# Reordering of deferred work in the step scheduler and in the last layer's gate epilogue (weight-split emission, deferred column output, staggered add / square / gain)

A Trainium2 kernel in Tile, reviewed for correctness before it was run.

## The reference

~~~python
import jax, jax.numpy as jnp
from jax import lax
import numpy as np
D_MODEL = 2048
BATCH = 1
SEQ = 256
DEPTH = 2
PLE_DIM = 256
D_FF = 4 * D_MODEL
EPS = 1e-6
NEG = -1e30
FORCE_BONUS = 1e6
LRU_WIDTH = D_MODEL // 2
LRU_HEADS = 16
LRU_HEAD_DIM = LRU_WIDTH // LRU_HEADS
CONV_WIDTH = 4
LRU_C = 8.0
POOL_WIDTH = D_MODEL // 2
POOL_WINDOWS = (2, 4, 8, 16)
POOL_GROUPS = len(POOL_WINDOWS)
POOL_GROUP_DIM = POOL_WIDTH // POOL_GROUPS
AB_IN = 2 * LRU_WIDTH + POOL_WIDTH
AB_MIX = LRU_WIDTH + POOL_WIDTH
N_HEADS = 16
HEAD_DIM = D_MODEL // N_HEADS
N_KV = 4
HPG = N_HEADS // N_KV
KV_WIDTH = N_KV * HEAD_DIM
CMP_LEN = 32
CMP_STRIDE = 16
CMP_HIDDEN = 512
SEL_LEN = 64
SEL_TOPN = 16
WINDOW = 512
N_BRANCH = 3
Q_BLOCK = 32
C_MIX = N_HEADS * HEAD_DIM
C_IN = C_MIX + 6 * KV_WIDTH + N_BRANCH * N_HEADS
N_EVEN = (DEPTH + 1) // 2
N_ODD = DEPTH // 2
kernel_name = 'hybrid_rglru_pool_nsa'
def rmsnorm(x, g):
    xf = x.astype(jnp.float32)
    y = xf * lax.rsqrt(jnp.mean(xf * xf, axis=-1, keepdims=True) + EPS)
    return (y * g.astype(jnp.float32)).astype(x.dtype)
def alibi_slopes():
    h = jnp.arange(1, N_HEADS + 1, dtype=jnp.float32)
    return jnp.exp2(-8.0 * h / N_HEADS).reshape(N_KV, HPG)
def causal_conv(x, w, b):
    S = x.shape[1]
    xp = jnp.pad(x, ((0, 0), (CONV_WIDTH - 1, 0), (0, 0)))
    out = b
    for k in range(CONV_WIDTH):
        out = out + xp[:, k:k + S] * w[k]
    return out
def _lin_combine(c1, c2):
    a1, b1 = c1
    a2, b2 = c2
    return a1 * a2, a2 * b1 + b2
def rg_lru(x, w_r, b_r, w_i, b_i, lam):
    B, S, W = x.shape
    xf = x.astype(jnp.float32)
    xh = xf.reshape(B, S, LRU_HEADS, LRU_HEAD_DIM)
    r = jax.nn.sigmoid(jnp.einsum('bshi,hij->bshj', xh, w_r.astype(jnp.float32)).reshape(B, S, W) + b_r.astype(jnp.float32))
    i = jax.nn.sigmoid(jnp.einsum('bshi,hij->bshj', xh, w_i.astype(jnp.float32)).reshape(B, S, W) + b_i.astype(jnp.float32))
    log_a = -LRU_C * r * jax.nn.softplus(-lam.astype(jnp.float32))
    a = jnp.exp(log_a)
    bvals = jnp.sqrt(-jnp.expm1(2.0 * log_a)) * (i * xf)
    _, h = lax.associative_scan(_lin_combine, (a, bvals), axis=1)
    return h.astype(x.dtype)
def pool_mixer(u, w, scale):
    B, S, _ = u.shape
    ug = u.astype(jnp.float32).reshape(B, S, POOL_GROUPS, POOL_GROUP_DIM)
    cs = jnp.cumsum(ug, axis=1)
    t = jnp.arange(S)
    outs = []
    for g, win in enumerate(POOL_WINDOWS):
        c = cs[:, :, g]
        prev = jnp.pad(c, ((0, 0), (win, 0), (0, 0)))[:, :S]
        cnt = jnp.minimum(t + 1, win).astype(jnp.float32)[None, :, None]
        outs.append((c - prev) / cnt - ug[:, :, g])
    d = jnp.stack(outs, axis=2)
    y = jnp.einsum('bsgi,gij->bsgj', d, w.astype(jnp.float32)).reshape(B, S, POOL_WIDTH)
    return (y * scale.astype(jnp.float32)).astype(u.dtype)
def ab_mixer(hn, w_in, conv_w, conv_b, w_r, b_r, w_i, b_i, lam, pool_w, pool_scale, w_out):
    z = hn @ w_in
    xr, gate, u = jnp.split(z, [LRU_WIDTH, 2 * LRU_WIDTH], axis=-1)
    xr = causal_conv(xr, conv_w, conv_b)
    y_lru = rg_lru(xr, w_r, b_r, w_i, b_i, lam) * jax.nn.gelu(gate)
    y_pool = pool_mixer(u, pool_w, pool_scale)
    return jnp.concatenate([y_lru, y_pool], axis=-1) @ w_out
def compress(kv, pos, w1, w2):
    S = kv.shape[1]
    n_cmp = (S - CMP_LEN) // CMP_STRIDE + 1
    idx = jnp.arange(n_cmp)[:, None] * CMP_STRIDE + jnp.arange(CMP_LEN)[None, :]
    blocks = kv[:, idx] + pos[None, None, :, None, :]
    hid = jax.nn.gelu(jnp.einsum('bnlgd,ldf->bngf', blocks, w1))
    return jnp.einsum('bngf,fd->bngd', hid, w2)
def nsa_mixer(hn, w_in, pos_k, w1_k, w2_k, pos_v, w1_v, w2_v, w_out):
    B, S, _ = hn.shape
    z = hn @ w_in
    splits = np.cumsum([C_MIX] + [KV_WIDTH] * 6).tolist()
    q, kc, vc, ks, vs, kw, vw, gl = jnp.split(z, splits, axis=-1)
    q = q.reshape(B, S, N_KV, HPG, HEAD_DIM) * (HEAD_DIM ** -0.5)
    kv_shape = (B, S, N_KV, HEAD_DIM)
    kc, vc, ks, vs, kw, vw = [a.reshape(kv_shape) for a in (kc, vc, ks, vs, kw, vw)]
    gates = jax.nn.sigmoid(gl.astype(jnp.float32)).reshape(B, S, N_BRANCH, N_KV, HPG)
    k_cmp = compress(kc, pos_k, w1_k, w2_k).astype(jnp.float32)
    v_cmp = compress(vc, pos_v, w1_v, w2_v).astype(jnp.float32)
    n_cmp = k_cmp.shape[1]
    n_sel = S // SEL_LEN
    top_n = min(SEL_TOPN, n_sel)
    cmp_start = jnp.arange(n_cmp) * CMP_STRIDE
    cmp_end = cmp_start + CMP_LEN - 1
    sel_start = jnp.arange(n_sel) * SEL_LEN
    ov = ((cmp_start[:, None] < sel_start[None, :] + SEL_LEN) & (cmp_start[:, None] + CMP_LEN > sel_start[None, :])).astype(jnp.float32)
    ks_blocks = ks.reshape(B, n_sel, SEL_LEN, N_KV, HEAD_DIM).transpose(0, 3, 1, 2, 4)
    vs_blocks = vs.reshape(B, n_sel, SEL_LEN, N_KV, HEAD_DIM).transpose(0, 3, 1, 2, 4)
    kw_pad = jnp.pad(kw, ((0, 0), (WINDOW, 0), (0, 0), (0, 0)))
    vw_pad = jnp.pad(vw, ((0, 0), (WINDOW, 0), (0, 0), (0, 0)))
    slopes = alibi_slopes()
    n_qblk = S // Q_BLOCK
    q_blocks = q.reshape(B, n_qblk, Q_BLOCK, N_KV, HPG, HEAD_DIM).swapaxes(0, 1)
    g_blocks = gates.reshape(B, n_qblk, Q_BLOCK, N_BRANCH, N_KV, HPG).swapaxes(0, 1)
    bi = jnp.arange(B)[:, None, None, None]
    gi = jnp.arange(N_KV)[None, :, None, None]
    jj = jnp.arange(n_sel)
    def one_block(args):
        blk, qb, gb = args
        t0 = blk * Q_BLOCK
        t = t0 + jnp.arange(Q_BLOCK)
        qf = qb.astype(jnp.float32)
        dist_c = (t[:, None] - cmp_end[None, :]).astype(jnp.float32)
        valid_c = dist_c >= 0
        s_c = jnp.einsum('bqghd,bngd->bghqn', qf, k_cmp) - slopes[None, :, :, None, None] * dist_c
        s_c = jnp.where(valid_c, s_c, NEG)
        p_c = jnp.where(valid_c, jax.nn.softmax(s_c, axis=-1), 0.0)
        o_c = jnp.einsum('bghqn,bngd->bqghd', p_c, v_cmp)
        imp = jnp.einsum('bghqn,nm->bgqm', p_c, ov)
        cur = t // SEL_LEN
        forced = (jj[None, :] == 0) | (jj[None, :] == cur[:, None]) | (jj[None, :] == cur[:, None] - 1)
        causal_s = sel_start[None, :] <= t[:, None]
        imp = jnp.where(forced, imp + FORCE_BONUS, imp)
        imp = jnp.where(causal_s, imp, NEG)
        _, idx = lax.top_k(imp, top_n)
        k_g = ks_blocks[bi, gi, idx].astype(jnp.float32)
        v_g = vs_blocks[bi, gi, idx].astype(jnp.float32)
        pos = idx[..., None] * SEL_LEN + jnp.arange(SEL_LEN)
        dist_s = (t[None, None, :, None, None] - pos).astype(jnp.float32)[:, :, None]
        s_s = jnp.einsum('bqghd,bgqnkd->bghqnk', qf, k_g) - slopes[None, :, :, None, None, None] * dist_s
        s_s = jnp.where(dist_s >= 0, s_s, NEG).reshape(B, N_KV, HPG, Q_BLOCK, top_n * SEL_LEN)
        p_s = jax.nn.softmax(s_s, axis=-1).reshape(B, N_KV, HPG, Q_BLOCK, top_n, SEL_LEN)
        o_s = jnp.einsum('bghqnk,bgqnkd->bqghd', p_s, v_g)
        kwb = lax.dynamic_slice_in_dim(kw_pad, t0, WINDOW + Q_BLOCK, axis=1).astype(jnp.float32)
        vwb = lax.dynamic_slice_in_dim(vw_pad, t0, WINDOW + Q_BLOCK, axis=1).astype(jnp.float32)
        s_pos = t0 - WINDOW + jnp.arange(WINDOW + Q_BLOCK)
        dist_w = t[:, None] - s_pos[None, :]
        valid_w = (dist_w >= 0) & (dist_w < WINDOW) & (s_pos[None, :] >= 0)
        s_w = jnp.einsum('bqghd,bkgd->bghqk', qf, kwb) - slopes[None, :, :, None, None] * dist_w.astype(jnp.float32)
        p_w = jax.nn.softmax(jnp.where(valid_w, s_w, NEG), axis=-1)
        o_w = jnp.einsum('bghqk,bkgd->bqghd', p_w, vwb)
        o = gb[:, :, 0, :, :, None] * o_c + gb[:, :, 1, :, :, None] * o_s + gb[:, :, 2, :, :, None] * o_w
        return o.astype(hn.dtype)
    o = lax.map(one_block, (jnp.arange(n_qblk), q_blocks, g_blocks))
    o = o.swapaxes(0, 1).reshape(B, S, C_MIX)
    return o @ w_out
def setup_inputs(seed: int = 0) -> dict:
    key = jax.random.key(seed)
    keys = iter(jax.random.split(key, 48))
    def nrm(shape, scale):
        return jax.random.normal(next(keys), shape, jnp.float32) * scale
    def gain(shape):
        return 1.0 + nrm(shape, 0.05)
    u = jax.random.uniform(next(keys), (N_EVEN, LRU_WIDTH), jnp.float32, 0.9, 0.999)
    s = u ** (1.0 / LRU_C)
    lam = jnp.log(s) - jnp.log1p(-s)
    return {
        'x': nrm((BATCH, SEQ, D_MODEL), 1.0),
        'p': nrm((DEPTH, BATCH, SEQ, PLE_DIM), 1.0),
        'ln_mix_g': gain((DEPTH, D_MODEL)),
        'ab_w_in': nrm((N_EVEN, D_MODEL, AB_IN), D_MODEL ** -0.5),
        'ab_conv_w': nrm((N_EVEN, CONV_WIDTH, LRU_WIDTH), CONV_WIDTH ** -0.5),
        'ab_conv_b': nrm((N_EVEN, LRU_WIDTH), 0.01),
        'ab_w_rgate': nrm((N_EVEN, LRU_HEADS, LRU_HEAD_DIM, LRU_HEAD_DIM), LRU_HEAD_DIM ** -0.5),
        'ab_b_rgate': nrm((N_EVEN, LRU_WIDTH), 0.1),
        'ab_w_igate': nrm((N_EVEN, LRU_HEADS, LRU_HEAD_DIM, LRU_HEAD_DIM), LRU_HEAD_DIM ** -0.5),
        'ab_b_igate': nrm((N_EVEN, LRU_WIDTH), 0.1),
        'ab_lambda': lam,
        'ab_pool_w': nrm((N_EVEN, POOL_GROUPS, POOL_GROUP_DIM, POOL_GROUP_DIM), POOL_GROUP_DIM ** -0.5),
        'ab_pool_scale': gain((N_EVEN, POOL_WIDTH)),
        'ab_w_out': nrm((N_EVEN, AB_MIX, D_MODEL), AB_MIX ** -0.5),
        'c_w_in': nrm((N_ODD, D_MODEL, C_IN), D_MODEL ** -0.5),
        'c_cmp_pos_k': nrm((N_ODD, CMP_LEN, HEAD_DIM), 0.02),
        'c_cmp_w1_k': nrm((N_ODD, CMP_LEN, HEAD_DIM, CMP_HIDDEN), (CMP_LEN * HEAD_DIM) ** -0.5),
        'c_cmp_w2_k': nrm((N_ODD, CMP_HIDDEN, HEAD_DIM), CMP_HIDDEN ** -0.5),
        'c_cmp_pos_v': nrm((N_ODD, CMP_LEN, HEAD_DIM), 0.02),
        'c_cmp_w1_v': nrm((N_ODD, CMP_LEN, HEAD_DIM, CMP_HIDDEN), (CMP_LEN * HEAD_DIM) ** -0.5),
        'c_cmp_w2_v': nrm((N_ODD, CMP_HIDDEN, HEAD_DIM), CMP_HIDDEN ** -0.5),
        'c_w_out': nrm((N_ODD, C_MIX, D_MODEL), C_MIX ** -0.5),
        'ln_mlp_g': gain((DEPTH, D_MODEL)),
        'mlp_w_up': nrm((DEPTH, D_MODEL, D_FF), D_MODEL ** -0.5),
        'mlp_w_down': nrm((DEPTH, D_FF, D_MODEL), D_FF ** -0.5),
        'ln_ple_g': gain((DEPTH, D_MODEL)),
        'ple_w_gate': nrm((DEPTH, D_MODEL, D_MODEL), D_MODEL ** -0.5),
        'ple_w_proj': nrm((DEPTH, PLE_DIM, D_MODEL), PLE_DIM ** -0.5),
        'ln_final_g': gain((D_MODEL,)),
    }
def reference(x, p, ln_mix_g, ab_w_in, ab_conv_w, ab_conv_b, ab_w_rgate, ab_b_rgate, ab_w_igate, ab_b_igate, ab_lambda, ab_pool_w, ab_pool_scale, ab_w_out, c_w_in, c_cmp_pos_k, c_cmp_w1_k, c_cmp_w2_k, c_cmp_pos_v, c_cmp_w1_v, c_cmp_w2_v, c_w_out, ln_mlp_g, mlp_w_up, mlp_w_down, ln_ple_g, ple_w_gate, ple_w_proj, ln_final_g):
    h = x
    for i in range(DEPTH):
        j = i // 2
        hn = rmsnorm(h, ln_mix_g[i])
        if i % 2 == 0:
            h = h + ab_mixer(hn, ab_w_in[j], ab_conv_w[j], ab_conv_b[j], ab_w_rgate[j], ab_b_rgate[j], ab_w_igate[j], ab_b_igate[j], ab_lambda[j], ab_pool_w[j], ab_pool_scale[j], ab_w_out[j])
        else:
            h = h + nsa_mixer(hn, c_w_in[j], c_cmp_pos_k[j], c_cmp_w1_k[j], c_cmp_w2_k[j], c_cmp_pos_v[j], c_cmp_w1_v[j], c_cmp_w2_v[j], c_w_out[j])
        hn = rmsnorm(h, ln_mlp_g[i])
        h = h + jnp.square(jax.nn.relu(hn @ mlp_w_up[i])) @ mlp_w_down[i]
        gate = jax.nn.sigmoid(rmsnorm(h, ln_ple_g[i]) @ ple_w_gate[i])
        h = h + gate * (p[i] @ ple_w_proj[i])
    return rmsnorm(h, ln_final_g)
_drawn_inputs = setup_inputs
def setup_inputs(seed=0):
    import zlib
    import numpy as np
    out = dict(_drawn_inputs(seed))
    spreads = {}
    factors = {'ab_conv_b': 3.471,
     'ab_b_rgate': 8.0,
     'ab_b_igate': 6.911,
     'c_cmp_pos_k': 200.0,
     'c_cmp_pos_v': 8.0,
     'ln_ple_g': 7.3}
    for name, (base, spread) in spreads.items():
        noise = np.random.default_rng([zlib.crc32(name.encode()), seed]).standard_normal(out[name].shape)
        drawn = base * np.exp(spread * noise) if base else spread * noise
        out[name] = __import__('jax').numpy.asarray(drawn.astype(out[name].dtype))
    for name, factor in factors.items():
        out[name] = (out[name] * factor).astype(out[name].dtype)
    return out
~~~

## The kernel before

This version passed the check below.

Parts that the change does not touch are left out, as marked.

~~~python
from contextlib import ExitStack
import numpy as np
import concourse.bass as bass
import concourse.tile as tile
from concourse import mybir
from concourse._compat import with_exitstack
F32 = mybir.dt.float32
F32R = mybir.dt.float32r
AF = mybir.ActivationFunctionType
OP = mybir.AluOpType
P = 128
T = 256
D = 2048
KD = D // P
FF = 8192
NH = 16
NKV = 4
HD = 128
NC = 15
EPS = 1e-6
MASK = 1.0e33
LOWEST = -3.0e38
GELU_C = 0.7978845608028654
GELU_S = 0.044715 ** 0.5
QSCALE = HD ** -0.5
SLOPES = [2.0 ** (-0.5 * (h + 1)) for h in range(NH)]
WINDOWS = (2, 4, 8, 16)
KCAT = 528
G_MIX, G_MLP, G_PLE = 0, 32, 64
V_CONV, V_CONVB, V_BR, V_BI, V_LAM, V_POOL = 0, 32, 40, 48, 56, 64
# ... lines 31 to 93 left out
def trunk(ctx: ExitStack, tc: tile.TileContext, a: dict, out: bass.AP):
    nc = tc.nc
    pool = lambda name, bufs, **kw: ctx.enter_context(tc.tile_pool(name=name, bufs=bufs, **kw))
# ... lines 97 to 105 left out
    def bank():
        return psp.tile([P, 512], F32, name="ps")
    def big(dt=F32R, shape=(P, 8, 512)):
        return bigp.tile(list(shape), dt, name="big")
    def utile():
        return sm.tile([P, 4, T], F32, name="u", bufs=1)
    def ttile():
        return sm.tile([P, T], F32, name="t", bufs=12)
    def bc(x, n):
        return x[:, None, :].to_broadcast([P, n, x.shape[-1]])
    gains = cp.tile([P, 96], F32, name="gains")
    h = cp.tile([P, 2, D], F32, name="h")
    ssq = cp.tile([P, 2, 4], F32, name="ssq")
    rs = cp.tile([P, 4, 2], F32, name="rs")
    jk = cp.tile([P, 512], F32, name="jk")
    vecs = cp.tile([P, 72], F32, name="vecs")
    posT = cp.tile([P, 64], F32, name="posT")
    rowok = cp.tile([P, 1], F32, name="rowok")
    ident = cp.tile([P, P], F32, name="ident")
    ones = cp.tile([P, P], F32, name="ones")
    epsb = cp.tile([P, 1], F32, name="epsb")
    acc = cp.tile([P, T], F32, name="acc")
    nc.gpsimd.memset(ones, 1.0)
    nc.gpsimd.memset(epsb, EPS)
    warm = cp.tile([P, 1], F32, name="warm")
    act.activation(warm, epsb, AF.Exp)
    nc.sync.dma_start(gains, a["gains"])
    xT = big(F32, (P, KD, T))
    def load_x(k0, k1):
        nc.sync.dma_start(xT[:, k0:k1, :], a["xT"][:, k0:k1, :])
    steps = []
    later = {}
    state = {"dma": 0, "sum": 0, "hi": 0, "lo": 0, "step": 0}
    loads, halves = [], []
    LOOK, AHEAD, SUMS = 3, 3, 4
    def emit_dma(u):
        ld = loads[u]
        ld["raw"] = rawp.tile([P, 4, 512], F32, name="raw")
        nk, w = ld["nk"], ld["w"]
        if u >= 4:
            nc.sync.dma_start(ld["raw"][:, :nk, :w], ld["src"])
            return
        for k, n in ((0, 1), (1, 1), (2, 2)) if u == 0 else ((0, 2), (2, 2)):
            load_x(4 * u + k, 4 * u + k + n)
            nc.sync.dma_start(ld["raw"][:, k:k + n, :w], ld["src"][:, k:k + n, :])
    def dmas(upto):
        while state["dma"] < len(loads) and state["dma"] <= upto:
            emit_dma(state["dma"])
            state["dma"] += 1
    def emit_sum(s):
        if "add" in halves[s]:
            u = halves[s]["at"][0]
            dmas(u)
            halves[s]["src"] = halves[s]["add"](loads[u]["raw"])
    def emit_hi(s):
        u, k0, nk = halves[s]["at"]
        dmas(u + AHEAD - 1)
        w = loads[u]["w"]
        if "add" not in halves[s]:
            at = k0 if isinstance(k0, slice) else slice(k0, k0 + nk)
            halves[s]["src"] = loads[u]["raw"][:, at, :w]
        halves[s]["hi"] = hip.tile([P, 2, 512], F32R, name="hi")
        for k in (slice(0, 1), slice(1, nk)) if s == 0 else (slice(0, nk),):
            act.activation(halves[s]["hi"][:, k, :w], halves[s]["src"][:, k, :], AF.Copy)
    def emit_lo(s):
        lo = halves[s]["lo"] = lop.tile([P, 2, 512], F32R, name="lo")
        src = halves[s]["src"]
        nk, w = src.shape[1], src.shape[2]
        for k in (slice(0, 1), slice(1, nk)) if s == 0 else (slice(0, nk),):
            dve.tensor_tensor(lo[:, k, :w], src[:, k, :], halves[s]["hi"][:, k, :w].bitcast(F32), op=OP.subtract)
    def splits(which, upto):
        while state[which] < len(halves) and state[which] <= upto:
            {"sum": emit_sum, "hi": emit_hi, "lo": emit_lo}[which](state[which])
            state[which] += 1
    def add_load(src, fns):
        nk, w = src.shape[1], src.shape[2]
        u = len(loads)
        loads.append({"src": src, "nk": nk, "w": w})
        for n, fn in enumerate(fns):
            halves.append({"at": (u, 2 * n, min(2, nk - 2 * n))})
            steps.append(("w", len(halves) - 1, fn))
    def add_blocks(src, parts):
        u = len(loads)
        loads.append({"src": src, "nk": 4, "w": 512})
        for k0, nk, add, fn in parts:
            halves.append({"at": (u, k0, nk)} if add is None else {"at": (u, k0, nk), "add": add})
            steps.append(("w", len(halves) - 1, fn))
    def add_hook(fn):
        steps.append(("h", None, fn))
    def after(n, fn):
        later.setdefault(state["step"] + n, []).append(fn)
    def stages(n, fns, at=0, every=1.0):
        for j in range(n):
            for i, f in enumerate(fns):
                after(at + int(j * every) + i, lambda f=f, j=j: f(j))
    def run():
        for kind, s, fn in steps:
            if kind == "h":
                fn()
                continue
            ahead = s + min(s, LOOK - 1)
            splits("sum", s + SUMS)
            splits("hi", ahead)
            splits("lo", s)
            fn(halves[s]["hi"], halves[s]["lo"])
            now = state["step"]
            for f in later.pop(now, []):
                f()
            splits("lo", ahead)
            state["step"] += 1
            halves[s].clear()
        while later:
            now = min(later)
            state["step"] = now
            for f in later.pop(now):
                f()
    def linear(w, c0, groups, X, done, order=None, packed=()):
        nk = w.shape[3]
        K = w.shape[1] * nk
        order = order or range(K)
        j0 = 0
        for G in groups:
            box = {}
            def half(hi, lo, j0=j0, G=G, n0=0, box=box):
                if n0 == 0:
                    box["b"] = Banks(bank() for _ in range((G + 1) // 2 if j0 in packed else G))
                    box["b"].packed = j0 in packed
                for kk in range(2):
                    x = X(order[n0 + kk])
                    first, last = n0 + kk == 0, n0 + kk == K - 1
                    for j in range(G):
                        cols = slice(j * P, (j + 1) * P)
                        if j0 in packed:
                            b = box["b"][j // 2][:, (j % 2) * T:(j % 2 + 1) * T]
                            mm = ((hi, 0), (hi, T), (lo, 0))
                            for n, (wt, x0) in enumerate(mm):
                                pe.matmul(b, lhsT=wt[:, kk, cols], rhs=x[:, x0:x0 + T], start=first and n == 0 and j % 2 == 0,
                                          stop=last and n == 2, skip_group_check=True)
                            continue
                        b = box["b"][j]
                        pe.matmul(b, lhsT=hi[:, kk, cols], rhs=x, start=first, stop=False, skip_group_check=True)
                        pe.matmul(b[:, T:], lhsT=lo[:, kk, cols], rhs=x[:, :T], start=False, stop=last,
                                  skip_group_check=True)
                if n0 == K - 2:
                    done(j0, box["b"])
            at_, col = divmod(c0 + j0 * P, 512)
            for n0 in range(0, K, nk):
                fns = [lambda hi, lo, f=half, nq=n0 + 2 * n: f(hi, lo, n0=nq) for n in range(nk // 2)]
                add_load(w[at_, order[n0] // nk][:, :, col:col + G * P], fns)
            j0 += G
    class Banks(list):
        packed = False
    class Sums:
        def __init__(self, banks):
            self.banks, self.packed, self.t = banks, banks.packed, {}
        def copy(self, j):
            if not self.packed:
                self.t[j] = ttile()
                act.activation(self.t[j], self.banks[j][:, T:], AF.Copy)
        def psum(self, j):
            return self.banks[j // 2][:, (j % 2) * T:(j % 2 + 1) * T]
        def add(self, j, dst=None):
            if self.packed:
                self.t[j] = ttile()
            dst = self.t[j] if dst is None else dst
            if self.packed:
                dve.tensor_copy(dst, self.psum(j))
            else:
                dve.tensor_tensor(dst, self.banks[j][:, :T], self.t[j], op=OP.add)
        def times(self, j, r, dst=None):
            if self.packed:
                self.t[j] = ttile()
                src = self.psum(j)
            else:
                self.add(j)
                src = self.t[j]
            dve.tensor_tensor(self.t[j] if dst is None else dst, src, r, op=OP.mult)
    def square(k):
        t = acc if k == 0 else ttile()
        act.activation(t, xT[:, k, :], AF.Square)
        return t
    def sum_up(k, t):
        if k:
            dve.tensor_tensor(acc, acc, t, op=OP.add)
    def rstd_first(st, key, at):
        std = ttile()
        def first():
            b = bank()
            pe.matmul(b[:, :T], lhsT=ones, rhs=acc, start=True, stop=True)
            act.activation(std, b[:, :T], AF.Sqrt, scale=1.0 / D, bias=epsb)
        def second():
            st[key] = sm.tile([P, T], F32, name="rstd", bufs=2)
# ... lines 298 to 307 left out
    def rstd_of():
        mean_square()
        act.activation(RSTD, MS, AF.Sqrt, scale=1.0 / D, bias=epsb)
        dve.reciprocal(RSTD, RSTD)
        dve.tensor_scalar(HALF, RSTD, 0.5, None, op0=OP.mult)
    def spread(st, key):
# ... lines 314 to 318 left out
        st[key] = sm.tile([P, T], F32, name="rstd", bufs=2)
# ... lines 320 to 332 left out
    W = lambda name, l=0: a[name][l]
    X0 = new_x()
    Y = new_x()
    ab = {}
    l0 = ExitStack()
    lp = l0.enter_context(tc.tile_pool(name="lp", bufs=1))
    invc = lp.tile([P, 4, 16], F32, name="invc")
    bdr = lp.tile([P, 2, 8, P], F32, name="bdr")
# ... lines 341 to 352 left out
    def load_pw(q):
        ab["pw"] = lp.tile([P, 2, 2, T], F32, name="pw")
# ... lines 355 to 374 left out
    def lru_consts():
        gp = nc.gpsimd
        lam = vecs[:, V_LAM:V_LAM + 8]
        v = cp.tile([P, 8, 8], F32, name="lrus")
# ... lines 379 to 393 left out
        c = ab["c"] = cp.tile([P, 3, 8], F32, name="lruc")
        for i, f in enumerate((-8.0, -16.0, 8.0)):
            gp.tensor_scalar(c[:, i, :], sp, f, None, op0=OP.mult)
    def lru_done(g):
        def done(j0, banks):
# ... lines 399 to 435 left out
            def root():
                act.activation(m_, m_, AF.Sqrt)
            def scan(j):
                dve.tensor_tensor(m_[:, j, :], m_[:, j, :], xc(j), op=OP.mult)
# ... lines 440 to 445 left out
    def pool_done(q):
        def done(j0, banks):
# ... lines 448 to 454 left out
            def level(lev):
                t0 = 2 if lev == 2 * q + 2 else 0
                sh = 1 << (lev - 1)
                src, dst = box["src"], bufs[lev % 2]
# ... lines 459 to 522 left out
    PLAIN, OWNR = (("Q2", "P3"), ("P4", "C4")), ("Q1", "Q5", "P7", "P6")
# ... lines 524 to 527 left out
    def tools():
        mp = ph["mp"] = ExitStack()
        pool_ = mp.enter_context(tc.tile_pool(name="mp", bufs=1))
# ... lines 531 to 534 left out
        S = big()
        ph["S"] = [S[:, 4 * i:4 * i + 4, :].rearrange("p a n -> p (a n)").rearrange(
            "p (i s n) -> p i s n", i=2, s=4) for i in range(2)]
        ph["f"] = pool_.tile([P, 2, 4, P], F32, name="f")
        ph["fx"] = pool_.tile([P, 2, 2, T], F32, name="fx")
        ph["pT"] = pool_.tile([P, 2, 512], F32R, name="pT")
    def wtiles():
        return utile().rearrange("p a b -> p (a b)").rearrange("p (n c) -> p n c", c=512), ph["w2"]
    def mm_set(src, order, X, post, own=(), S=None, between={}, hooks={}, by_n=None):
        B, n_set = ph["B"], ph["sets"]
        ph["sets"] += 1
        order = list(order)
        roles = {r: (i + 4 * n_set) % 8 for i, r in enumerate(PLAIN[0] + PLAIN[1] + OWNR)}
        begun = set()
        owned = [p for p in order if p in own]
        last = {r: owned[-1] if r in OWNR else order[-1] for r in roles if owned or r not in OWNR}
        w = {}
        def acc_of(r):
            while len(B) <= roles[r]:
                B.append(bank())
            return B[roles[r]]
        def product(r, x, hi, lo, n, end):
            b = acc_of(r)
            x_hi, x_lo = x
            pe.matmul(b, lhsT=x_hi, rhs=hi[:, n, :], start=r not in begun, stop=False, skip_group_check=True)
            pe.matmul(b, lhsT=x_lo, rhs=hi[:, n, :], start=False, stop=False, skip_group_check=True)
            pe.matmul(b, lhsT=x_hi, rhs=lo[:, n, :], start=False, stop=end, skip_group_check=True)
            begun.add(r)
        def A(p, k, t):
            x = X(2 * p + k)
            return x[:, t * P:(t + 1) * P], x[:, T + t * P:T + (t + 1) * P]
        def plain(p, k):
            def fn(hi, lo):
                for n in range(2):
                    for t in range(2):
                        product(PLAIN[t][n], A(p, k, t), hi, lo, n, k == 1 and p == order[-1])
                if k == 1 and p == order[-1]:
                    post(w.get("w"), [[acc_of(PLAIN[t][n]) for n in range(2)] for t in range(2)])
            return fn
        def own_fns(p):
            i = own.index(p)
            def sx(x):
                v = S[:, i, x - 1, :]
                return v[:, :P], v[:, P:]
            def slot():
                ph["nT"] += 1
                return ph["T"][ph["nT"] % 3]
            def first(raw):
                t = w["t"] = slot()
                dve.tensor_tensor(t, raw[:, 0::3, :], raw[:, 1:2, :].to_broadcast([P, 2, 512]), op=OP.add)
                return t
            def second(raw):
                t = slot()
                dve.tensor_tensor(t[:, 0], w["t"][:, 0], raw[:, 3], op=OP.add)
                dve.tensor_tensor(t[:, 1], t[:, 0], raw[:, 2], op=OP.add)
                return t
            def fn(*what):
                def f(hi, lo):
                    for n, (r, x) in enumerate(what):
                        product(r, x() if callable(x) else sx(x), hi, lo, n, False if r in PLAIN[0] + PLAIN[1] else p == last[r])
                    if p == owned[-1] and what[0][0] == "P6":
                        for d, g in enumerate((out1, out2, out3)):
                            after(d, g)
                return f
            return [(0, 1, None, fn(("Q1", lambda: A(p, 0, 0)))),
                    (2, 2, None, fn(("Q2", lambda: A(p, 1, 0)), ("P3", 4))),
                    (0, 2, first, fn(("Q5", 1), ("P7", 3))),
                    (0, 2, second, fn(("P6", 2), ("P4", lambda: A(p, 1, 1))))]
        def out1():
            w1, w2 = w["w"] = wtiles()
            for to, r in ((w1[:, 0], "Q1"), (w2[:, 0], "P7"), (w2[:, 1], "Q5")):
                act.activation(to, acc_of(r), AF.Copy)
            dve.tensor_tensor(w1[:, 1], acc_of("P6"), w1[:, 0], op=OP.subtract)
        def out2():
            w1, w2 = w["w"]
            dve.scalar_tensor_tensor(w2[:, 0], w2[:, 0], -1.0, w1[:, 1], op0=OP.mult, op1=OP.subtract)
            dve.tensor_tensor(w1[:, 1], w1[:, 1], w2[:, 1], op=OP.subtract)
        def out3():
            w1, w2 = w["w"]
            dve.scalar_tensor_tensor(w2[:, 1], w2[:, 0], -1.0, w2[:, 1], op0=OP.mult, op1=OP.subtract)
        def column(p, n):
            def fn(hi, lo):
                for k in range(2):
                    for t in range(2):
                        product(PLAIN[t][n], A(p, k, t), hi, lo, k, k == 1 and p == order[-1])
                if p == order[-1]:
                    by_n(n, [acc_of(PLAIN[t][n]) for t in range(2)])
            return fn
        for i, p in enumerate(order):
            if by_n and i == len(order) - 2:
                us = [len(loads), len(loads) + 1]
                for q in order[i:]:
                    loads.append({"src": src(q), "nk": 4, "w": 512})
                for n in range(2):
                    for u, q in zip(us, order[i:]):
                        halves.append({"at": (u, slice(n, 4, 2), 2)})
                        steps.append(("w", len(halves) - 1, column(q, n)))
                return
            if i in between:
                between[i]()
            if i in hooks:
                add_hook(hooks[i])
            parts = own_fns(p) if p in own else [(0, 2, None, plain(p, 0)), (2, 2, None, plain(p, 1))]
            add_blocks(src(p), parts)
    def scratch(banks, i):
        return banks[i % 2][i // 2].rearrange("p (j t) -> p j t", t=T)
    def turn(banks, i, of):
        b = scratch(banks, i)
        for j in range(2):
            for t in range(2):
                pe.transpose(b[:, j, t * P:(t + 1) * P], of(t, i // 2, (2 * i + j) % 4), ident)
    def s_sums(a11, a12, a21, a22):
        f = ph["f"]
        for o, x, y, op in ((0, a22, a21, OP.subtract), (1, f[:, :, 0], a11, OP.add),
                            (2, a21, a11, OP.subtract), (3, a12, f[:, :, 1], OP.subtract)):
            dve.tensor_tensor(f[:, :, o], x, y, op=op)
    SUM_PAIRS = (2, 3)
    ORDER = (0, 1, 4, 5, 2, 6, 3, 7)
    def h_out(n2, r, X, gi, sx=None, w_first=True):
        def post(w, banks):
            hb = lambda t, n: h[:, t, n2 * 1024 + n * 512:n2 * 1024 + (n + 1) * 512]
            def wide(t):
                ht = h[:, t, n2 * 1024:(n2 + 1) * 1024].rearrange("p (n c) -> p n c", c=512)
                if r is None:
                    dve.tensor_tensor(ht, ht, w[t], op=OP.add)
                else:
                    dve.scalar_tensor_tensor(ht, w[t], r[:, t:t + 1], ht, op0=OP.mult, op1=OP.add)
            def adds(n):
                for t in range(2):
                    if r is None:
                        dve.tensor_tensor(hb(t, n), hb(t, n), banks[t][n], op=OP.add)
                    else:
                        dve.scalar_tensor_tensor(hb(t, n), banks[t][n], r[:, t:t + 1], hb(t, n), op0=OP.mult, op1=OP.add)
            at = 0 if w is None else 3
            for t in range(0 if w is None else 2):
                after(1 + t, lambda t=t: wide(t))
            for n in range(2):
                after(at + n, lambda n=n: adds(n))
            if X is not None:
                x_after(n2, banks, X, gi, sx, at)
        return post
    def x_after(n2, banks, X, gi, sx=None, at=0):
        hb = lambda t, n: h[:, t, n2 * 1024 + n * 512:n2 * 1024 + (n + 1) * 512]
        gain = lambda k: gains[:, gi + k:gi + k + 1]
        def squares(n):
            for t in range(2):
                act.activation(jk, hb(t, n), AF.Square, accum_out=ssq[:, t, 2 * n2 + n:2 * n2 + n + 1])
        def back(n):
            for i in (2 * n, 2 * n + 1):
                turn(banks, i, lambda t, n, c: hb(t, n)[:, c * P:(c + 1) * P])
        def high(i):
            for j in range(2):
                k = 8 * n2 + 2 * i + j
                split_hi(X(k), scratch(banks, i)[:, j], scale=gain(k))
        def low(i):
            for j in range(2):
                k = 8 * n2 + 2 * i + j
                dve.scalar_tensor_tensor(X(k)[:, T:], scratch(banks, i)[:, j], gain(k), X(k)[:, :T].bitcast(F32),
                                         op0=OP.mult, op1=OP.subtract)
        def keep(i):
            for j in range(2):
                k = 2 * i + j
                act.activation(ph["fx"][:, i - SUM_PAIRS[0], j], scratch(banks, i)[:, j], AF.Copy, scale=gain(k))
        def sums():
            s_sums(*(ph["fx"][:, :, j, t * P:(t + 1) * P] for t in range(2) for j in range(2)))
        def s_high():
# ... lines 701 to 733 left out
    def mlp(l, X, Xn):
        H = new_x()
        def up_out(q, n2):
            def post(w, banks):
                W = w or wtiles()
                def adds(n):
                    for t in range(2):
                        if w:
                            dve.tensor_tensor(W[t][:, n], banks[t][n], W[t][:, n], op=OP.add)
                def relu(n):
                    for t in range(2):
                        act.activation(W[t][:, n], W[t][:, n] if w else banks[t][n], AF.Relu)
                    for t in range(2):
                        act.activation(W[t][:, n], W[t][:, n], AF.Square)
                def back(n):
                    for i in (2 * n, 2 * n + 1):
                        turn(banks, i, lambda t, n, c: W[t][:, n, c * P:(c + 1) * P])
                def high(i):
                    k = 2 * i
                    act.activation(Hs[n2][:, k:k + 2, :T], scratch(banks, i), AF.Copy)
                def low(i):
                    k = 2 * i
                    dve.tensor_tensor(Hs[n2][:, k:k + 2, T:], scratch(banks, i), Hs[n2][:, k:k + 2, :T].bitcast(F32),
                                      op=OP.subtract)
                def sums():
                    v = [W[t][:, 1].rearrange("p (i j c) -> p i j c", j=2, c=P) for t in range(2)]
                    s_sums(v[0][:, :, 0], v[0][:, :, 1], v[1][:, :, 0], v[1][:, :, 1])
                def s_back(i):
                    b = scratch(banks, i).rearrange("p j (s n) -> p (j s) n", n=P)
                    for o in range(4):
                        pe.transpose(b[:, o], ph["f"][:, i, o], ident)
                def s_split(i):
                    b = scratch(banks, i).rearrange("p j (s n) -> p (j s) n", n=P)
                    S = ph["S"][1][:, i]
                    act.activation(S[:, :, :P], b, AF.Copy)
                    dve.tensor_tensor(S[:, :, P:], b, S[:, :, :P].bitcast(F32), op=OP.subtract)
                for n in range(2):
                    after(n, lambda n=n: (adds(n), relu(n)))
                    after(1 + n, lambda n=n: back(n))
                    for i in (2 * n, 2 * n + 1):
                        after(2 + n, lambda i=i: high(i))
                        after(2 + n, lambda i=i: low(i))
                if n2 == 0:
                    after(4, sums)
                    for i in range(2):
                        after(5, lambda i=i: s_back(i))
                        after(6, lambda i=i: s_split(i))
            return post
        Hs = []
        def start():
            H(15)
            Hs.extend(H.tiles)
            ple_load(l)
        add_hook(start)
        for q in range(4):
            for n2 in range(2):
                post = up_out(q, n2)
                if q == 0 and n2 == 0:
                    post = (lambda post: lambda w, banks: (after(0, r2_of), post(w, banks)))(post)
                mm_set(lambda p, q=q, n2=n2: a["mlp_w_up"][l][q][n2][p], ORDER, X, post, SUM_PAIRS, LazyS(0))
            for n2 in range(2):
                mm_set(lambda p, q=q, n2=n2: a["mlp_w_down"][l][n2][8 * q + p], ORDER, H,
                       h_out(n2, R2, Xn if q == 3 else None, G_PLE + 16 * l), SUM_PAIRS, LazyS(1))
    def ple(l, X, Xn):
        st = {}
        def proj(n2):
            def post(w, banks):
                e = st["e"]
                for t in range(2):
                    for n in range(2):
                        act.activation(e[:, t, n2 * 1024 + n * 512:n2 * 1024 + (n + 1) * 512], banks[t][n], AF.Copy, scale=0.5)
            n_set = ph["sets"]
            mm_set(lambda p: a["ple_w_proj"][l][n2][p], [0], lambda k: ph["pT"][:, k, :], post)
            ph["sets"] = n_set
        def gate(n2):
            hb = lambda t, n: h[:, t, n2 * 1024 + n * 512:n2 * 1024 + (n + 1) * 512]
            eb = lambda t, n: st["e"][:, t, n2 * 1024 + n * 512:n2 * 1024 + (n + 1) * 512]
            gb = lambda n: st["g"][:, n2 * 1024 + n * 512:n2 * 1024 + (n + 1) * 512]
            hg = lambda t, n: st["hg"][:, t, n2 * 1024 + n * 512:n2 * 1024 + (n + 1) * 512]
            def last(n, banks):
                W = st.setdefault("W", None) or wtiles()
                st["W"] = W if n == 0 else None
                end = n2 == 1 and n == 1
                for t in range(2):
                    act.activation(W[t][:, n], banks[t], AF.Tanh, scale=HALF[:, t:t + 1])
                if end:
                    act.activation(warm, epsb, AF.Sqrt)
                for t in range(2):
                    dve.scalar_tensor_tensor(W[t][:, n], W[t][:, n], 1.0, eb(t, n), op0=OP.add, op1=OP.mult)
                    dve.tensor_tensor(hb(t, n), hb(t, n), W[t][:, n], op=OP.add)
                    last_square(t, n2, n)
                for t in range(0 if end else 2):
                    dve.tensor_tensor(hg(t, n), hb(t, n), gb(n), op=OP.mult)
                if end:
                    finish()
            def post(w, banks):
                if l == 1:
                    for n in range(2):
                        after(n, lambda n=n: last(n, [banks[t][n] for t in range(2)]))
                    return
                W = wtiles()
                def tanh(n):
                    for t in range(2):
                        act.activation(W[t][:, n], banks[t][n], AF.Tanh, scale=HALF[:, t:t + 1])
                def add(n):
                    for t in range(2):
                        dve.scalar_tensor_tensor(W[t][:, n], W[t][:, n], 1.0, eb(t, n), op0=OP.add, op1=OP.mult)
                        dve.tensor_tensor(hb(t, n), hb(t, n), W[t][:, n], op=OP.add)
                for n in range(2):
                    after(n, lambda n=n: tanh(n))
                    after(n, lambda n=n: add(n))
                x_after(n2, banks, Xn, G_MIX + 16)
                if n2 == 1:
                    after(4, rstd_of)
            return post, last
        def load_e():
            st["e"] = big(F32, (P, 2, D))
            if l == 1:
                st["g"] = big(F32, (P, 2, D))[:, 0]
                st["hg"] = big(F32, (P, 2, D))
                g = a["gfin"]
                nc.scalar.dma_start(st["g"], g.to_broadcast([P, D]))
        def last_square(t, n2, n):
            act.activation(jk, h[:, t, n2 * 1024 + n * 512:n2 * 1024 + (n + 1) * 512], AF.Square,
                           accum_out=ssq[:, t, 2 * n2 + n:2 * n2 + n + 1])
        def finish():
            mean_square()
            act.activation(RSTD, MS, AF.Sqrt, scale=1.0 / D, bias=epsb)
            dve.reciprocal(RSTD, RSTD)
            o = st["hg"]
            c = slice(1536, 2048)
            for t in range(2):
                r = RSTD[:, t:t + 1]
                dve.scalar_tensor_tensor(o[:, t, c], h[:, t, c], r, st["g"][:, c], op0=OP.mult, op1=OP.mult)
                b = slice(768 * t, 768 * t + 768)
                act.activation(o[:, 0, b], o[:, 0, b], AF.Copy, scale=RSTD[:, 0:1])
                nc.sync.dma_start(out[:, 0, b], o[:, 0, b])
            nc.sync.dma_start(out[:, :, c], o[:, :, c])
            for t in range(2):
                b = slice(768 * t, 768 * t + 768)
                dve.tensor_scalar(o[:, 1, b], o[:, 1, b], RSTD[:, 1:2], None, op0=OP.mult)
                nc.sync.dma_start(out[:, 1, b], o[:, 1, b])
        add_hook(load_e)
        for n2 in range(2):
            post, last = gate(n2)
            mm_set(lambda p, n2=n2: a["ple_w_gate"][l][n2][p], range(8), X, post, between={4: lambda n2=n2: proj(n2)},
                   hooks={5: rstd_of} if n2 == 0 else {}, by_n=last if l == 1 and n2 == 1 else None)
        add_hook(ph["close"])
    X1 = new_x()
    begin()
    out_sets(a["ab_w_out"], [*range(4, 8), *range(4)], Y, X1, G_MLP, mid=l0.close)
    X2 = new_x()
    mlp(0, X1, X2)
    X3 = new_x()
    ple(0, X2, X3)
    l1 = ExitStack()
    at = {}
    def open1():
        kp = l1.enter_context(tc.tile_pool(name="kp", bufs=1))
        at["kp"] = kp
        at["kcat"] = kp.tile([P, NKV, KCAT], F32, name="kcat")
        vv = big(F32, (P, 4096))
        at["vs"], at["vw"] = (vv[:, i * 1024:(i + 1) * 1024].rearrange("p (g i d) -> p g i d", i=2, d=P)
                              for i in range(2))
        at["w2"] = [vv[:, 2048 + i * 512:2560 + i * 512].rearrange("p (c d) -> p c d", d=P) for i in range(2)]
        at["gcols"] = vv[:, 3072:3840].rearrange("p (k c) -> p k c", c=48)
        at["vc"] = kp.tile([P, NKV, P], F32, name="vc")
        at["dm"] = kp.tile([P, 272 + KCAT], F32, name="dm")
        at["gates"] = kp.tile([P, 2, 3 * NH], F32, name="gates")
        nc.gpsimd.memset(at["kcat"][:, :, 271:272], 0.0)
        nc.gpsimd.memset(at["vc"][0:16], 0.0)
        nc.scalar.dma_start(at["dm"], a["dmat"])
        for i, n in enumerate(("c_cmp_w2_k", "c_cmp_w2_v")):
            nc.scalar.dma_start(at["w2"][i], a[n])
        nc.scalar.dma_start(at["gcols"], a["c_w_gates"])
    def blocks_done(which):
        def done(j0, banks):
            if which == 0:
# ... lines 912 to 932 left out
    def compress_steps(which):
        w1 = a["c_cmp_w1_k" if which == 0 else "c_cmp_w1_v"]
        box = {}
        def half(hi, lo, l0_):
            blk = at["blk%d" % which]
            if l0_ == 0:
                box["b"] = bank()
            for ll in range(2):
                l_ = l0_ + ll
                for n, w in enumerate((hi, lo)):
                    pe.matmul(box["b"], lhsT=blk[:, l_, :], rhs=w[:, ll, :], start=(l_ == 0 and n == 0),
                              stop=(l_ == 31 and n == 1), skip_group_check=True)
# ... lines 945 to 948 left out
        for l4 in range(0, 32, 4):
            yield w1[l4 // 4], [lambda hi, lo, q=l4 + 2 * n: half(hi, lo, q) for n in range(2)]
    def compress_out(which, s):
        b = bank()
# ... lines 953 to 969 left out
    def compress_kv(which, x):
        w2 = at["w2"][which]
        b = bank()
        if which == 0:
            for c in range(4):
                pe.matmul(b[:, :64], lhsT=w2[:, c, :], rhs=x[:, c, :], start=(c == 0), stop=(c == 3))
            act.activation(at["kcat"][:, :, 256:271], b[:, :60].rearrange("p (g n) -> p g n", n=NC),
                           AF.Copy, scale=0.5)
        else:
            for g in range(NKV):
                for c in range(4):
# ... lines 981 to 983 left out
    def keys_done(which):
        def done(j0, banks):
            ts = Sums(banks)
            kcat = at["kcat"]
            def put(g):
                if which == 0:
                    ts.times(g, at["rstd"], kcat[:, g, 272:528])
                else:
                    ts.add(g)
                    for i, to in ((1, 0), (0, 128)):
# ... lines 994 to 1041 left out
    O = new_x()
    def queries_done(h0, banks):
# ... lines 1044 to 1050 left out
        for j in range(n):
# ... lines 1052 to 1056 left out
            after(0, put)
            every = 1 if h0 + n == NH else 8 // n
            first = (0 if every == 1 else 1) + every * j
            for d, f in enumerate((att_scores, att_max, att_exp, att_scale, att_values, att_out)):
                after(first + d, lambda f=f, hh=hh, st=st: f(hh, st))
            after(first + (5 if every == 1 else 6), lambda hh=hh, st=st: split_lo(O(hh), st["o"][:, :T]))
    SEG = ((0, 128, 144, 272), (0, 256, 272, 528))
    BRANCH = (2, 0, 1)
# ... lines 1065 to 1074 left out
    def att_max(hh, st):
        dm = at["dm"]
        mz = st["mz"] = sm.tile([P, 3, 2, 3], F32, name="mz", bufs=4)
# ... lines 1078 to 1160 left out
def kernel(**inputs):
# ... lines 1162 to 1166 left out
    for n, v in given.items():
        arrays[f"in_{n}"] = v
        aps[n] = nc.dram_tensor(f"in_{n}", v.shape, mybir.dt.from_np(v.dtype), kind="ExternalInput").ap()
    out = nc.dram_tensor("out_0", (P, 2, D), F32, kind="ExternalOutput").ap()
# ... lines 1171 to 1176 left out
~~~

## The change

The change smooths the vector and scalar work that follows the matmuls of the last gated block. In each step the low halves of the coming weights are now split before the step's deferred callbacks, so the tensor engine is fed first, and the per-column output of the final weight set becomes a deferred callback too. The final layer's epilogue is cut into `add(t)` and `times_gain(t)` pieces spread over following steps. Only the very last column still runs its adds directly before `finish()`.

~~~diff
--- before.py
+++ after.py
@@ -207,12 +207,12 @@
             splits("sum", s + SUMS)
             splits("hi", ahead)
             splits("lo", s)
             fn(halves[s]["hi"], halves[s]["lo"])
+            splits("lo", ahead)
             now = state["step"]
             for f in later.pop(now, []):
                 f()
-            splits("lo", ahead)
             state["step"] += 1
             halves[s].clear()
         while later:
             now = min(later)
@@ -617,9 +617,9 @@
                 for k in range(2):
                     for t in range(2):
                         product(PLAIN[t][n], A(p, k, t), hi, lo, k, k == 1 and p == order[-1])
                 if p == order[-1]:
-                    by_n(n, [acc_of(PLAIN[t][n]) for t in range(2)])
+                    after(0, lambda: by_n(n, [acc_of(PLAIN[t][n]) for t in range(2)]))
             return fn
         for i, p in enumerate(order):
             if by_n and i == len(order) - 2:
                 us = [len(loads), len(loads) + 1]
@@ -815,22 +815,29 @@
                 st["W"] = W if n == 0 else None
                 end = n2 == 1 and n == 1
                 for t in range(2):
                     act.activation(W[t][:, n], banks[t], AF.Tanh, scale=HALF[:, t:t + 1])
-                if end:
-                    act.activation(warm, epsb, AF.Sqrt)
-                for t in range(2):
+                def add(t):
                     dve.scalar_tensor_tensor(W[t][:, n], W[t][:, n], 1.0, eb(t, n), op0=OP.add, op1=OP.mult)
                     dve.tensor_tensor(hb(t, n), hb(t, n), W[t][:, n], op=OP.add)
                     last_square(t, n2, n)
-                for t in range(0 if end else 2):
+                def times_gain(t):
                     dve.tensor_tensor(hg(t, n), hb(t, n), gb(n), op=OP.mult)
                 if end:
+                    add(0)
+                    add(1)
                     finish()
+                    return
+                for t in range(2):
+                    after(t, lambda t=t: add(t))
+                    if n2 == 0:
+                        after(4 + 2 * n + t, lambda t=t: times_gain(t))
+                    else:
+                        after(t, lambda t=t: times_gain(t))
             def post(w, banks):
                 if l == 1:
                     for n in range(2):
-                        after(n, lambda n=n: last(n, [banks[t][n] for t in range(2)]))
+                        after(2 * n, lambda n=n: last(n, [banks[t][n] for t in range(2)]))
                     return
                 W = wtiles()
                 def tanh(n):
                     for t in range(2):
~~~

## The check

The check is the build for the chip, then a run in the instruction-level simulator with its race detector on. The run must end, and the outputs must be finite and agree with the reference within bounds. The ways it can end:

A. it passes
B. a data race: two accesses to the same memory (SBUF, PSUM or DRAM) that nothing orders, a PSUM bank conflict among them
C. a semaphore race: a wait that different increments can meet, or an increment or clear that is not ordered with a wait and can change what the wait sees
D. deadlock or hang: instructions wait on each other for ever, whether the build finds the cycle, the simulator stops, or the run times out
E. NaN or inf turns up in an output or on the way
F. wrong values: finite, but they differ from the reference by more than the check allows
G. a read of memory that was never written or still holds another tile's data, or an access out of bounds
H. the build refuses the kernel: no space, an operand or instruction that the hardware rules do not allow, or a check of the builder such as low-precision accumulation
I. the chip stops the program with an error

## The review, before the run

**Step loop.** `splits("lo", ahead)` now precedes the callbacks. `emit_lo` reads only weight data (`raw`, or sums from earlier `emit_sum` calls) and `hi`, and no callback shown produces these. The order of `lo` tiles among themselves is unchanged. Safe.

**Closure in `column`.** The lambda in `after(0, lambda: by_n(n, ...))` captures `n` as a parameter of `column`, so there is no late binding. It is registered from the step's `fn`, before `later.pop(now, [])`, so it runs in the same step. Safe.

**PSUM banks.** The first gate half's banks are read by `Tanh` at s0 and s0+2, where s0 is the step of `post`. The next user of those banks, `proj(1)`, comes about eight steps later. Safe.

**`after` called from inside a callback.** This is the place that deserves the least trust.
- `run` does `for f in later.pop(now, []): f()` and increments `state["step"]` only afterwards.
- The list for `now` has already been removed from the dict. A callback that calls `after(0, g)` therefore creates a new `later[now]` that the loop never visits.
- That list is picked up only by the final `while later:`, after every step has run.

In the old version `last` registered nothing, so the hole was harmless. Now `last` is always a callback, through `after(2 * n, ...)` in `post` and the new `after(0, ...)` around `by_n`. It calls `after(t, lambda t=t: add(t))`, which for t = 0 is `after(0, ...)`.

**Which calls are orphaned.**
- (n2=0, n=0) and (n2=0, n=1): `add(0)` is orphaned. `add(1)` runs one step later as meant. `times_gain(0)` runs at offset 4+2n from its own `last`, on an `hb` that has not had its add.
- (n2=1, n=0): both `add(0)` and `times_gain(0)` are orphaned, because `after(t, lambda t=t: times_gain(t))` is also zero for t = 0.
- (n2=1, n=1): `add(0)`, `add(1)` and `finish()` are called directly in the last weight step, before `while later:`.

**What `finish()` then sees.**
- `mean_square()` uses `ssq[:, 0, 0..2]`, which still holds squares from the earlier `x_after`. These are finite but stale.
- The t = 1 trip of its loop takes `b = slice(768, 1536)` and runs `act.activation(o[:, 0, b], o[:, 0, b], AF.Copy, scale=RSTD[:, 0:1])`, where `o` is `st["hg"]`.
- `hg[:, 0, 1024:1536]` is written only by `times_gain(0)` of (n2=1, n=0), and that is emitted after this read.
- Dependencies follow emission order, so the late write is held behind the read. The `big` slot has held other tiles before, so those 512 columns still carry an earlier tile's bytes and the simulator refuses the read.
- If the read were tolerated, row half 0 would still be wrong: three of its four 512-column blocks lack the gate add, and its rstd is stale.

**Slot deadlock over `u` (bufs=1).** The orphaned `add(0)` of n2=0 still uses the old `W[0]`, while n2=1 needs a new `u` tile.
- The accessors of the old tile are the multiply and the add into `h[:, 0, 0:1024]`. For their data they need only `e`, the old tanh and that part of `h`.
- `finish()` reads `h` only in columns 1536:2048. By data alone: With range-based tracking there is no cycle; with coarser tracking there could be one.
- The square that must follow `mean_square` does not touch `u`.

**Closed pool.** `ph["close"]` runs before the leftovers, but orphaned t = 0 work uses `sm`, `bigp` and `cp` tiles, not `ph["w2"]`. Safe.

**Numerics and semaphores.** There are no hand-written semaphores, and the arithmetic of each piece is unchanged. Dropping the warm `Sqrt` affects only timing.

Chances: A 3%, B 2%, C 1%, D 11%, E 6%, F 13%, G 61%, H 2%, I 1%.
Forecast: G

## The result

The version deadlocked.

~~~text
DeadlockException: Deadlock detected!
Tile u_18513 (needed by I-18514, InstActivation from kernel.py::818) is waiting for a slot of tag 'u' (without tag= or offset=, a tile's tag is its name) of pool 'sm' (bufs=1); all of that tag's slots are held by u_18226.
If the tiles on a line above must be live at the same time, raise bufs= for their tag or give some of them another tag.
  line 1178, in kernel: with tile.TileContext(nc) as tc:
~~~

## The repair

A later version passed the same check. Against the failing version:

~~~diff
--- before.py
+++ after.py
@@ -204,20 +204,21 @@
                 fn()
                 continue
             ahead = s + min(s, LOOK - 1)
             splits("sum", s + SUMS)
             splits("hi", ahead)
             splits("lo", s)
             fn(halves[s]["hi"], halves[s]["lo"])
             splits("lo", ahead)
             now = state["step"]
-            for f in later.pop(now, []):
-                f()
+            while now in later:
+                for f in later.pop(now):
+                    f()
             state["step"] += 1
             halves[s].clear()
         while later:
             now = min(later)
             state["step"] = now
             for f in later.pop(now):
                 f()
     def linear(w, c0, groups, X, done, order=None, packed=()):
         nk = w.shape[3]
~~~

## Why

**The fault.** `run` drains the callbacks of a step with `for f in later.pop(now, []): f()`. `pop` removes the list from the dict, and `state["step"]` advances only after the loop. A callback that itself calls `after(0, ...)` creates a new `later[now]`, and nothing visits that list until the closing `while later:`.

In the earlier version `last` registered nothing. The change makes `last` register `after(t, lambda t=t: add(t))`, and `last` now always runs as a callback. For n2 = 0 it comes through `after(2 * n, ...)`. For n2 = 1 it comes through the new `after(0, lambda: by_n(...))`. So for t = 0 the piece lands in a list already taken away. Left over to the end are `add(0)` of both n for n2 = 0, and `add(0)` with `times_gain(0)` of n2 = 1, n = 0.

**From there to the message.** Line 818, counted from the hunk header, is the Tanh in `last`. `last` takes a `u` tile through `wtiles()` only when n = 0, because n = 1 reuses `st["W"]`. The tag has one slot: `name="u", bufs=1`.

The waiter is the n2 = 1, n = 0 trip. At the n2 = 0 trip nothing has yet been left over, so nothing new could hold an older tile.

In code order:
1. n2 = 0 writes the old `u` tile with Tanh.
2. n2 = 1, n = 0 writes the new one; this is the waiter.
3. The last column and `finish()` follow.
4. Only then, in `while later:`, come the two `add(0)` calls that still read and write the old tile; this is the holder.

The old tile cannot be released before its last accessors. The waiter precedes them in the code, and it needs their tile's slot.

Being later in the code is not enough for a deadlock by itself, since ready work may be reordered where no `tc.manual_schedule()` fixes the engine's order. Something must also keep a leftover access behind the waiter, such as a dependence on work that itself waits for the new tile. The leftover add writes `hb(0, n)` in `h`. `finish()` reads `h`, and the n2 = 1 adds write it. Dependence tracking on `h` coarser than these column blocks would close the loop. The text shown does not say which edge closed it. `ph["close"]`, `mean_square` and the pool setup are left out.

**The repair.** `while now in later: for f in later.pop(now): f()` repeats until no callback remains for the step. Each `add(0)` is then emitted in the step of its `last`. For n2 = 0 the remaining `add(1)` calls follow one step later and work on `ph["w2"]`, not on `u`, so all accesses to the old `u` tile precede the next `wtiles()`.

This cures the cause. It also restores the order add, square, gain, `finish()`, and that version passed the same check. The hunk holds nothing else. The closing `while later:` needed no change, since it already picks up a key registered again.

Raising `bufs=` for `u`, as the message offers, would at most remove the slot wait (not run). The late adds would remain. `finish()` would use stale `ssq` sums and blocks of `st["hg"]` without their gate add, and would scale columns 1024:1536 of half 0 before `times_gain(0)` writes them.

The slip in `run` was present before the change. The change is the first shown here that depends on it.

## On a chip

The slot cycle is found when the kernel is built, so this version never reaches a chip. If more slots let it build, the code's emission order would put the late adds and squares after `finish()` and the results would be wrong there too; this rests on the code alone and was not run.

## The review in hindsight

The review named the cause exactly: the popped list, the orphaned `after(0, ...)`, and the four leftover calls. It then chose G.

The step that went wrong is to judge by data alone in "With range-based tracking there is no cycle; with coarser tracking there could be one.", without asking whether `tc.manual_schedule()` fixes the engine's order. D received 11%. The same paragraph already held the whole inversion. `u` has `bufs=1`, the n2 = 1 Tanh takes the slot, and the old tile's last accessors come later in the code. They also write `h`, which `finish()` reads in other columns.

It also did not weigh order. Slot deadlocks are found at the build, while the refused read of `hg` it forecast needs the simulator to run. Of two consequences of one cause, the build-time one shows first if it occurs at all.

## What to carry to other kernels

When work is moved into nested deferred callbacks, check whether the queue drain sees entries added to the current step while it drains; a single `pop` followed by a `for` does not. Then list, for each single-slot tag, the last access of the old tile and the first write of the next in emission order. An old access emitted after the new write stands only if it can be scheduled ahead, so check whether `tc.manual_schedule()` fixes its engine's order. Do not answer such a message with more `bufs=` before asking why the old tile is still in use.
